# A change to a kernel

A Trainium2 kernel in raw Bass. Each change is traced through the code before it is run; then its result is given, and at the end why.

## The inputs

From the reference program:

~~~python
D_MODEL = 1024
BATCH = 1
SEQ = 512
DEPTH = 2
NORM_EPS = 1e-6
ROPE_BASE = 10000.0
RW_HEADS = 4
RW_HEAD_DIM = 64
RW_DIM = RW_HEADS * RW_HEAD_DIM
RW_DECAY_RANK = 32
RW_A_RANK = 32
RW_V_RANK = 32
RW_GATE_RANK = 64
RW_GN_EPS = 64e-5
RW_IN = 3 * RW_DIM + RW_DECAY_RANK + RW_A_RANK + RW_GATE_RANK
RET_HEADS = 4
RET_HEAD_DIM = 64
RET_DIM = RET_HEADS * RET_HEAD_DIM
RET_CHUNK = 128
RET_IN = 4 * RET_DIM
MLA_HEADS = 8
MLA_NOPE = 64
MLA_ROPE = 32
MLA_V = 64
MLA_Q_RANK = 384
MLA_KV_RANK = 256
MLA_DIM = MLA_HEADS * MLA_V
MLA_IN = MLA_Q_RANK + MLA_KV_RANK + MLA_ROPE
ATTN_BLOCK = 128
IN_DIM = RW_IN + RET_IN + MLA_IN
MIX_DIM = RW_DIM + RET_DIM + MLA_DIM
D_FF = -(-(8 * D_MODEL) // (3 * 256)) * 256
N_EVEN = (DEPTH + 1) // 2
N_ODD = DEPTH // 2
RG_WIDTH = D_MODEL
RG_HEADS = 8
RG_HEAD_DIM = RG_WIDTH // RG_HEADS
RG_CONV = 4
RG_C = 8.0
RG_CONV_LEFT = 2
SC_WIDTH = D_MODEL
SC_CONV = 3
SC_CONV_LEFT = 1
EVEN_IN = 2 * RG_WIDTH + 4 * SC_WIDTH
GLA_HEADS = 4
def setup_inputs(seed=0):
    out = dict(first_inputs(seed))
    for name, value in second_inputs(seed + 1).items():
        if name != "x":
            out[name + "_2"] = value
    return out
def setup_inputs(seed=0):
    import zlib
    import numpy as np
    out = dict(_drawn_inputs(seed))
    spreads = {}
    factors = {'rw_gn_b': 3.125,
     'rw_v0': 28.192,
     'mla_q_norm': 3.71,
     'rg_gate_b_2': 8.0,
     'rw_v1': 6.404,
     'rw_v2': 6.641}
    for name, (base, spread) in spreads.items():
        noise = np.random.default_rng([zlib.crc32(name.encode()), seed]).standard_normal(out[name].shape)
        drawn = base * np.exp(spread * noise) if base else spread * noise
        out[name] = jnp.asarray(drawn.astype(out[name].dtype))
    for name, factor in factors.items():
        out[name] = (out[name] * factor).astype(out[name].dtype)
    return out
~~~

## The kernel

This version passes the check below. Parts that the changes do not touch are left out, as marked.

~~~python
from contextlib import ExitStack
import numpy as np
import concourse.bass as bass
from concourse import mybir
ALU = mybir.AluOpType
ACT = mybir.ActivationFunctionType
F32 = mybir.dt.float32
F32R = mybir.dt.float32r
I32 = mybir.dt.int32
AX_X = mybir.AxisListType.X
P = 128
D = 1024
T = 512
NT = T // P
# ... lines 15 to 18 left out
RW_DIM = RW_H * RW_HD
# ... lines 20 to 22 left out
RW_CHUNK = 64
NC = T // RW_CHUNK
HALF_E = float(np.exp(-0.5))
RET_H = 4
# ... lines 27 to 72 left out
NCON = sum(c for _, c in CON.values())
# ... lines 74 to 259 left out
    def up(self, sem):
        self.given[id(sem)] = self.given.get(id(sem), 0) + 1
        self.sem, self.value = sem, self.given[id(sem)]
        return sem
# ... lines 264 to 266 left out
def two_blocks(nc, x_in, pos_in, slabs_in, par_in, small_in, gates_in, con_in, out):
    with ExitStack() as ctx:
# ... lines 269 to 281 left out
        arena = sb("arena", [P, 53, T])
        arena_split = nc.alloc_sbuf_tensor_at("arena_split", [P, 53, T], F32R, offset=arena_at)
        con = sb("con", [P, NCON])
# ... lines 285 to 297 left out
        def A(t, n=1):
            return arena[:, t:t + n, :]
        def R(t):
            return arena_split[:, t, :]
        def flat(t, n):
            return arena[:, t:t + n, :].rearrange("p a b -> p (a b)")
# ... lines 304 to 318 left out
        psum_ready, act_released, dve_released = sem("psum_ready"), sem("act_released"), sem("dve_released")
# ... lines 320 to 403 left out
        def finished(key):
            return book[key][0] + 1
        def bank(key):
            return banks[book[key][0] % BANKS]
        def taken(key):
            _, who, count = book[key]
            return released[who], count
        block = ctx.enter_context(nc.Block())
        @block.tensor
        def _(pe):
            cnt = Count()
            def group(key, owner):
                n = len(order)
                if n >= BANKS:
                    _, who, count = book[order[n - BANKS]]
                    pe.wait_ge(released[who], count)
                owned[owner].append(key)
                book[key] = (n, owner, len(owned[owner]))
                order.append(key)
                return banks[n % BANKS]
# ... lines 424 to 434 left out
            def product(out, weight, right, start, stop):
                pe.matmul(out, weight[0], right[0], start=start, stop=False)
                pe.matmul(out, weight[0], right[1], start=False, stop=False)
                return pe.matmul(out, weight[1], right[0], start=False, stop=stop)
            def split_gemm(key, owner, weights, rights, step=None):
                b = group(key, owner)
                for k, (w, r) in enumerate(zip(weights, rights)):
                    if step:
                        step(k)
# ... lines 444 to 451 left out
            def gemm(key, owner, out_rows, weights, rights, step=None, N=T):
                b = group(key, owner)
                for k, (w, r) in enumerate(zip(weights, rights)):
                    if step:
                        step(k)
                    mm = pe.matmul(b[out_rows, 0:N], w, r, start=(k == 0), stop=(k == len(weights) - 1))
                mm.then_inc(psum_ready, 1)
            hn_parts = parts(range(HN_HIGH, HN_HIGH + DT), range(HN_LOW, HN_LOW + DT))
            rows = slice(0, P)
            def wtiles(view, first, kt, m=P):
                return [view[:, first + k * m:first + (k + 1) * m] for k in range(kt)]
            def pair(name, keys, owners, step=None):
                for n, (key, owner) in enumerate(zip(keys, owners)):
                    split_gemm(key, owner, split_tiles(split_slab(name), n * DT * P, DT), hn_parts,
                               step if n == 0 else None)
            def parts_step(k):
                pe.wait_ge(parts_ready, cnt.next(parts_ready))
            def token_major(out, name, j, start, stop):
                high, low = split_slab(name)
                js = slice(j * P, (j + 1) * P)
                for k in range(DT):
                    ks = slice(k * 256, (k + 1) * 256)
                    mm = product(out, tuple(x[:, js] for x in hn_parts[k]), (high[:, ks], low[:, ks]),
# ... lines 475 to 479 left out
            def latent_norms(l):
# ... lines 481 to 485 left out
                gemm(("krot", l), "dve", slice(64, 96), [cst("rot_mla")[64:96, :]], [A(30)[64:96, 0, :]])
# ... lines 487 to 494 left out
            def decay_and_rate(l):
                pe.wait_ge(lora_ready, cnt.next(lora_ready))
                low_rank(l, 0, slice(0, 32))
                low_rank(l, 1, slice(32, 64))
            def mla(l):
                q96, k96 = A(0, 8), A(31, 8)
                pe.wait_ge(latent_ready, cnt.next(latent_ready))
                for n in range(2):
                    v = slab(f"q_up{l}_{n}")
                    for i in range(4):
                        hd = 4 * n + i
                        v = slab(f"q_up{l}_{n}")
                        gemm(("q", l, hd), "act", slice(0, MLA_QK), wtiles(v, i * QT * MLA_QK, QT, MLA_QK),
                             [A(25 + k)[:, 0, :] for k in range(QT)])
                lat = [A(28 + k)[:, 0, :] for k in range(KVT)]
                for hd in range(MLA_H):
                    v = slab(f"kv_up{l}")
                    gemm(("kn", l, hd), "act", slice(0, 64), wtiles(v, hd * KVT * 64, KVT, 64), lat)
                    pe.wait_ge(*taken(("q", l, hd)))
                    gemm(("qrot", l, hd), "dve", slice(64, 96), [cst("rot_mla")[64:96, :]], [q96[64:96, hd, :]])
                for j in range(NT):
# ... lines 516 to 520 left out
                units = [(hd, i) for hd in range(MLA_H) for i in range(NT)]
                for u in range(len(units) + 3):
                    if u < len(units):
# ... lines 524 to 527 left out
                        gemm(("s", l, u), "act", rows, [q96[0:MLA_QK, hd, i * P:(i + 1) * P]],
                             [k96[0:MLA_QK, hd, 0:(i + 1) * P]], N=(i + 1) * P)
                    if 0 <= u - 2 < len(units):
                        w = u - 2
                        pe.wait_ge(*taken(("s", l, w)))
                        b = group(("t", l, w), "dve")
# ... lines 534 to 537 left out
                    if 0 <= u - 3 < len(units):
# ... lines 539 to 541 left out
                        if w == 0:
                            pe.wait_ge(*taken(("vt", l, NT - 1)))
                        gemm(("pv", l, w), "dve", rows, [A(50 + w % 2)[:, 0, j * P:(j + 1) * P] for j in range(i + 1)],
                             [A(39 + j)[:, 0, hd * 64:(hd + 1) * 64] for j in range(i + 1)], N=64)
                if l:
                    gemm(("vlow", l), "act", slice(0, 32), [small[:, V1 + 32 * k:V1 + 32 * (k + 1)] for k in range(2)],
# ... lines 548 to 552 left out
                for m in range(4):
                    b = group(("ot", l, m), "act")
                    for i in range(NT):
# ... lines 556 to 558 left out
                    pe.wait_ge(*taken(("vlow", l)))
                    for hp in range(2):
                        gemm(("vgate", l, hp), "act", rows, [small[0:32, V2 + hp * P:V2 + (hp + 1) * P]],
                             [A(2)[0:32, 0, :]])
            def retention(l):
# ... lines 564 to 587 stand in the diff
                    gemm(("rss", l, hp), "act", rows, [cst("ones64")], [A(41 + hp)[:, 0, :]])
            def rwkv(l):
                pe.wait_ge(bonus_product_ready, cnt.next(bonus_product_ready))
                for hp in range(2):
                    gemm(("bonus", l, hp), "dve", rows, [cst("ones64")], [A(37 + hp)[:, 0, :]])
                pe.wait_ge(scan_inputs_ready, cnt.next(scan_inputs_ready))
                pe.wait_ge(values_ready, cnt.next(values_ready))
                for n, src in enumerate((14, 33, 35, 27)):
                    if src == 27:
                        pe.wait_ge(k_carried, cnt.next(k_carried))
                    for hp in range(2):
                        b = group(("tok", l, n, hp), "act")
                        for j in range(NT):
                            mm = pe.transpose(b[:, j * P:(j + 1) * P], A(src + hp)[:, 0, j * P:(j + 1) * P],
# ... lines 602 to 622 stand in the diff
                    for n, b in enumerate(LEVELS):
                        pe.wait_ge(lower_off_ready, cnt.next(lower_off_ready))
                        for e in range(2):
                            if n:
                                pe.wait_ge(*taken(("Xt", l, hp, n - 1, e)))
                            else:
                                pe.wait_ge(inverse_ready, cnt.next(inverse_ready))
                            bk = group(("T1", l, hp, n, e), "act")
                            for j in range(NT):
                                js = slice(j * P, (j + 1) * P)
                                mm = pe.matmul(bk[:, js], Lo[:, e, js], Xt[:, e, js], start=(j == 0), stop=(j == 3))
                            mm.then_inc(psum_ready, 1)
                        for e in range(2):
# ... lines 636 to 638 left out
                            bk = group(("Xt", l, hp, n, e), "dve")
                            for j in range(NT):
                                js = slice(j * P, (j + 1) * P)
                                mm = pe.matmul(bk[:, js], X[:, e, js], T1[:, e, js], start=(j == 0), stop=(j == 3))
                            mm.then_inc(psum_ready, 1)
                            if n < len(LEVELS) - 1:
                                bk = group(("X", l, hp, n, e), "dve")
                                for j in range(NT):
                                    js = slice(j * P, (j + 1) * P)
                                    mm = pe.matmul(bk[:, js], T1[:, e, js], X[:, e, js], start=(j == 0), stop=(j == 3))
# ... lines 649 to 651 left out
                    bk = group(("MV", l, hp), "act")
                    pe.wait_ge(*taken(("tok", l, 0, 1)))
                    for j in range(NT):
                        for e in range(2):
                            js = slice(j * P, (j + 1) * P)
                            c0 = j * P + e * 64
                            mm = pe.matmul(bk[:, c0:c0 + 64], A(51 + e)[:, 0, js], tokm(41, j, 2 * hp + e),
# ... lines 659 to 666 stand in the diff
                    mm.then_inc(psum_ready, 1)
                    pe.wait_ge(*taken(("MV", l, hp)))
                    bk = group(("U", l, hp), "act")
                    for j in range(NT):
                        for e in range(2):
                            js = slice(j * P, (j + 1) * P)
                            c0 = j * P + e * 64
                            mm = pe.matmul(bk[:, c0:c0 + 64], Xt[:, e, js], A(35 + hp)[:, 0, c0:c0 + 64],
# ... lines 675 to 684 stand in the diff
                    if c:
                        pe.wait_ge(state_ready, cnt.next(state_ready))
                        for e in range(2):
                            bk = group(("sa", l, c, e), "dve")
                            er = slice(64 * e, 64 * e + 64)
                            for hp in range(2):
                                mm = pe.matmul(bk[r, hp * 64:(hp + 1) * 64], A(25 + hp)[er, 0, cs],
                                               state[er, c * P + hp * 64:c * P + (hp + 1) * 64],
                                               start=(hp == 0), stop=(hp == 1))
                            mm.then_inc(psum_ready, 1)
                        own_scores(c)
# ... lines 696 to 722 stand in the diff
                for hp in range(2):
                    pe.wait_ge(*taken(("y", l, hp)))
                    gemm(("ymean", l, hp), "dve", rows, [cst("ones64")], [A(49 + hp)[:, 0, :]])
                for hp in range(2):
                    pe.wait_ge(y_squares_ready, cnt.next(y_squares_ready))
                    gemm(("yvar", l, hp), "act", rows, [cst("ones64")], [A(51 + hp)[:, 0, :]])
            pe.wait_ge(ones_loaded, 16)
            for l in range(DEPTH):
# ... lines 731 to 743 left out
                for n in range(2):
                    b = group(("rv", l, n), "act")
# ... lines 746 to 757 left out
                for m in range(DT // 2):
                    w = out_weights(m)
                    bk = group(("o", l, m), "dve")
                    held.append((bk, w))
                    for k in MIX_ORDER[:-2]:
                        if m == 0:
                            parts_step(k)
                        product(bk[:, :], w[k], mix[k], k == MIX_ORDER[0], False)
                for m, (bk, w) in enumerate(held):
                    for k in MIX_ORDER[-2:]:
                        if m == 0:
                            parts_step(k)
                        mm = product(bk[:, :], w[k], mix[k], False, k == MIX_ORDER[-1])
# ... lines 771 to 800 left out
            for m in range(2):
                w = split_tiles(split_slab(f"even_out{m}"), 0, 2 * DT)
                bk = group(("eo", m), "act")
                held.append((bk, w))
                for k in EVEN_ORDER[:-2]:
                    if m == 0:
                        parts_step(k)
                    product(bk[:, :], w[k], mix[k], k == EVEN_ORDER[0], False)
            for m, (bk, w) in enumerate(held):
                for k in EVEN_ORDER[-2:]:
                    if m == 0:
                        parts_step(k)
                    mm = product(bk[:, :], w[k], mix[k], False, k == EVEN_ORDER[-1])
# ... lines 814 to 831 left out
            for n in range(4):
                for jj in range(2):
                    b = group(("gv", n, jj), "act")
# ... lines 835 to 844 left out
            def gla_scores(hd):
                pe.wait_ge(gla_inputs_ready, cnt.next(gla_inputs_ready))
                for d in range(2):
                    b = group(("gs", hd, d), "dve")
                    for j in range(NT):
                        js = slice(j * P, (j + 1) * P)
                        mm = pe.matmul(b[:, js], gla_t(hd, d, 2)[:, js], gla_t(hd, d, 1)[:, js], start=(j == 0), stop=(j == NT - 1))
                    mm.then_inc(psum_ready, 1)
                for d in range(2):
                    b = group(("gkt", hd, d), "act")
                    for j in range(NT):
                        js = slice(j * P, (j + 1) * P)
                        mm = pe.transpose(b[:, js], gla_t(hd, d, 0)[:, js], cst("ident"))
# ... lines 858 to 874 stand in the diff
                    pe.wait_ge(*taken(("gkv", hd, d, GLA_PARTS[-1])))
                for eh in range(2):
                    b = group(("go", hd, eh), "act")
                    for j in range(NT):
                        js = slice(j * P, (j + 1) * P)
                        pe.matmul(b[:, js], gv(j)[:, hd * 256 + eh * P:hd * 256 + (eh + 1) * P], A(GLA_PT + hd % 2)[:, 0, js],
                                  start=(j == 0), stop=False)
                    for n in range(1, NC):
                        for d in range(2):
                            c = n if d == 0 else NC - 1 - n
                            s = gla_state(hd, d, n)
                            mm = pe.matmul(b[:, c * 64:(c + 1) * 64], s[:, eh * P:(eh + 1) * P],
                                           gla_t(hd, d, 1)[:, c * 64:(c + 1) * 64], start=False,
                                           stop=(n == NC - 1 and d == 1))
# ... lines 889 to 903 left out
            for m in range(DT // 2):
                w = split_tiles(split_slab(f"odd_out{m // 2}"), (m % 2) * DT * P, DT)
                bk = group(("oo", m), "act")
                held.append((bk, w))
                for k in range(DT - 2):
                    if m == 0:
                        parts_step(k)
                    product(bk[:, :], w[k], mix[k], k == 0, False)
            for m, (bk, w) in enumerate(held):
                for k in range(DT - 2, DT):
                    if m == 0:
                        parts_step(k)
                    mm = product(bk[:, :], w[k], mix[k], False, k == DT - 1)
# ... lines 917 to 921 left out
        def _(act):
            cnt = Count()
            f = act.activation
            def copy_out(key, dst, rows=slice(0, P), n=T, scale=1.0, func=ACT.Copy):
                act.wait_ge(psum_ready, finished(key))
                b = bank(key)
                f(dst, b[rows, 0:n], func, scale=scale).then_inc(cnt.up(act_released), 1)
# ... lines 929 to 935 left out
            def deviation(key, t, n, eps=0):
                act.wait_ge(psum_ready, finished(key))
                b = bank(key)
# ... lines 939 to 951 left out
            def high(dst, src):
                f(R(dst), src, ACT.Copy).then_inc(cnt.up(high_ready), 1)
# ... lines 954 to 959 left out
            for l in range(DEPTH):
# ... lines 961 to 973 left out
                praw = flat(47, 4)
# ... lines 975 to 988 left out
                copy_out(("kr", l), A(30)[64:96, 0, :], rows=slice(64, 96))
# ... lines 990 to 1023 left out
                for n, (dst, bias) in enumerate(((25, "w0"), (29, "a0"))):
                    for hp in range(2):
                        act.wait_ge(psum_ready, finished(("z", l, n, hp)))
                        b = bank(("z", l, n, hp))
                        f(A(dst + hp)[:, 0, :], b[:, :], ACT.Sigmoid, bias=pr(f"{bias}{l}", hp)).then_inc(cnt.up(act_released), 1)
# ... lines 1029 to 1068 left out
                for n in range(4):
                    for hp in range(2):
                        dst = A((41, 43, 45, 47)[n], 2).rearrange("p a (j d) -> p (a j) d", d=RW_DIM)
# ... lines 1072 to 1075 left out
                for hp in range(2):
# ... lines 1077 to 1089 left out
                    dst = A(31, 2).rearrange("p a (j d) -> p (a j) d", d=RW_DIM)
                    f(dst[:, :, hp * P:(hp + 1) * P], b[:, :].rearrange("p (j d) -> p j d", d=P), ACT.Copy).then_inc(cnt.up(act_released), 1)
                for k in MIX_ORDER[0:4]:
                    high(MIX_HIGH[k], A(k)[:, 0, :])
                act.wait_ge(*taken(("sa", l, NC - 1, 1)))
# ... lines 1095 to 1224 left out
            for n in range(4):
# ... lines 1226 to 1230 left out
                for jj in range(2):
                    act.wait_ge(psum_ready, finished(("gv", n, jj)))
                    b = bank(("gv", n, jj))
                    dst = A(8 + 4 * jj, 4).rearrange("p (i a) d -> p i (a d)", i=2)
# ... lines 1235 to 1280 left out
        def _(dve):
# ... lines 1282 to 1297 left out
            def invert(key, t):
                dve.wait_ge(*taken(key))
# ... lines 1300 to 1310 left out
            def low(dst, src, high):
                dve.wait_ge(high_ready, cnt.next(high_ready))
                tt(R(dst), src, R(high).bitcast(F32), SUB).then_inc(cnt.up(parts_ready), 1)
# ... lines 1314 to 1338 left out
            def residual(key, slab_of, gained=False):
                acc = A(51)[:, 0, :]
                for m in range(DT + 1):
                    if m < DT:
                        prepare(slab_of(m))
                        dve.wait_ge(psum_ready, finished(key(m)))
                        b = bank(key(m))
                        tt(h[:, m, :], h[:, m, :], b[:, :], ADD).then_inc(cnt.up(dve_released), 1)
# ... lines 1347 to 1357 left out
            for l in range(DEPTH):
# ... lines 1359 to 1362 left out
                if l == 0:
# ... lines 1364 to 1373 left out
                    for n in range(2):
                        ang = trig[:, 2 * n, :]
                        o, _ = CON["inv_freq"]
                        ts(ang, posf, con[:, o + n:o + n + 1], None, MUL).then_inc(cnt.up(dve_done), 1)
# ... lines 1378 to 1393 left out
                for m in range(RW_PA):
# ... lines 1395 to 1398 left out
                    dst = A(10 + m)[:, 0, :]
                    ts(dst, praw[:, o + 1:o + 513], omu[:, l, m:m + 1], None, MUL).then_inc(cnt.up(dve_done), 1)
                    dve.wait_ge(cnt.sem, cnt.value)
                    stt(dst, praw[:, o:o + T], pr(f"mu{l}", m), dst, MUL, ADD).then_inc(cnt.up(praw_used), 1)
# ... lines 1403 to 1406 left out
                b = bank(("krot", l))
                kr, tmp = A(30)[64:96, 0, :], A(5)[64:96, 0, :]
                tt(tmp, b[64:96, :], sin_m[64:96], MUL).then_inc(cnt.up(dve_released), 1)
# ... lines 1410 to 1422 left out
                for i in range(4):
                    dve.wait_ge(psum_ready, finished(("rrot", l, i)))
                    b = bank(("rrot", l, i))
                    x, tmp = A(17 + i)[:, 0, :], A(4 + i)[:, 0, :]
                    tt(tmp, b[:, :], sin_r, MUL).then_inc(cnt.up(dve_released), 1)
# ... lines 1428 to 1463 left out
                for hd in range(MLA_H):
                    dve.wait_ge(psum_ready, finished(("qrot", l, hd)))
                    b = bank(("qrot", l, hd))
                    q, tmp = A(hd)[64:96, 0, :], A(50 + hd % 3)[64:96, 0, :]
                    tt(tmp, b[64:96, :], sin_m[64:96], MUL).then_inc(cnt.up(dve_released), 1)
# ... lines 1469 to 1477 left out
                for u in range(MLA_H * NT + 3):
                    if u < MLA_H * NT:
                        i = u % NT
                        dve.wait_ge(psum_ready, finished(("s", l, u)))
                        b = bank(("s", l, u))
# ... lines 1483 to 1489 left out
                    if 0 <= w < MLA_H * NT:
                        n = (w % NT + 1) * P
                        dve.wait_ge(psum_ready, finished(("t", l, w)))
                        b = bank(("t", l, w))
                        if w >= 2:
                            dve.wait_ge(psum_ready, finished(("pv", l, w - 2)))
                        cp(A(50 + w % 2)[:, 0, 0:n], b[:, 0:n]).then_inc(cnt.up(dve_released), 1)
                        dve.reciprocal(stat[:, 3, w:w + 1], stat[:, 2, w:w + 1]).then_inc(cnt.up(dve_done), 1)
                    w = u - 3
                    if w >= 0:
                        hd, i = w // NT, w % NT
                        if u >= MLA_H * NT:
                            dve.wait_ge(cnt.sem, cnt.value)
                        dve.wait_ge(psum_ready, finished(("pv", l, w)))
                        b = bank(("pv", l, w))
                        ts(A(43 + i)[:, 0, hd * 64:(hd + 1) * 64], b[:, 0:64], stat[:, 3, w:w + 1], None,
                                      MUL).then_inc(cnt.up(dve_released), 1)
# ... lines 1507 to 1516 left out
                def keys():
                    for hp in range(2):
                        a = A(29 + hp)[:, 0, :]
                        dve.wait_ge(*taken(("z", l, 1, hp)))
                        ts(A(37 + hp)[:, 0, :], a, pr(f"k_a{l}", hp), oka[:, l, hp:hp + 1], MUL, ADD).then_inc(cnt.up(dve_done), 1)
                        dve.wait_ge(cnt.sem, cnt.value)
                        tt(k_(hp), k_(hp), A(37 + hp)[:, 0, :], MUL).then_inc(cnt.up(dve_done), 1)
                        tt(a, a, A(31 + hp)[:, 0, :], MUL).then_inc(cnt.up(dve_done), 1)
                        dve.wait_ge(cnt.sem, cnt.value)
                        stt(A(37 + hp)[:, 0, :], r_(hp), pr(f"r_k{l}", hp), k_(hp), MUL, MUL).then_inc(cnt.up(bonus_product_ready if hp else dve_done), 1)
                def decayed():
# ... lines 1528 to 1531 left out
                    tt(A(29, 2), A(29, 2), A(35, 2), MUL).then_inc(cnt.up(dve_done), 1)
                    tt(A(10, 2), A(10, 2), A(27, 2), MUL).then_inc(cnt.up(r_decayed), 1)
                    dve.wait_ge(k_decayed, cnt.next(k_decayed))
                    dve.wait_ge(cnt.sem, cnt.value)
                    for hp in range(2):
                        end = decay_end[:, hp, :, None].broadcast_to((P, NC, RW_CHUNK))
# ... lines 1538 to 1556 stand in the diff
                    y = A(39 + hp)[:, 0, :]
                    tt(y, y, A(hp)[:, 0, :], MUL).then_inc(cnt.up(dve_done), 1)
                    dve.wait_ge(cnt.sem, cnt.value)
                    tt(A(2 + hp)[:, 0, :], y, A(23 + hp)[:, 0, :], MUL).then_inc(cnt.up(mix_ret_ready if hp else dve_done), 1)
                dve.wait_ge(values_ready, cnt.next(values_ready))
                for hp in range(2):
                    dve.wait_ge(psum_ready, finished(("bonus", l, hp)))
                    b = bank(("bonus", l, hp))
                    tt(A(37 + hp)[:, 0, :], b[:, :], v_(hp), MUL).then_inc(cnt.up(dve_released), 1)
                prepare(f"out{l}_0")
                def bc(name):
                    return cst(name)[:, None, :].broadcast_to((P, NT, P))
                def four(ap):
                    return ap.rearrange("p (j t) -> p j t", t=P)
                for hp in range(2):
                    Xt, X = A(23, 2), A(21, 2)
                    for e in range(2):
                        dve.wait_ge(psum_ready, finished(("N", l, hp, e)))
                        b = bank(("N", l, hp, e))
                        tt(four(Xt[:, e, :]), four(b[:, :]), bc("upper_pair"), MUL).then_inc(cnt.up(dve_released), 1)
                        dve.wait_ge(*taken(("L", l, hp, e)))
                        tt(four(X[:, e, :]), four(A(17 + e)[:, 0, :]), bc("lower_pair"), MUL).then_inc(cnt.up(dve_done), 1)
                    dve.wait_ge(cnt.sem, cnt.value)
                    for e in range(2):
                        tt(four(X[:, e, :]), four(X[:, e, :]), bc("ident"), ADD).then_inc(cnt.up(dve_done), 1)
                        tt(four(Xt[:, e, :]), four(Xt[:, e, :]), bc("ident"), ADD).then_inc(cnt.up(inverse_ready), 1)
                    for e in range(2):
                        dve.wait_ge(psum_ready, finished(("M", l, hp, e)))
                        b = bank(("M", l, hp, e))
                        tt(four(A(51 + e)[:, 0, :]), four(b[:, :]), bc("upper_strict"), MUL).then_inc(cnt.up(dve_released), 1)
                    for n in range(len(LEVELS)):
                        for e in range(2):
                            for which, M in (("Xt", Xt), ("X", X))[:1 if n == len(LEVELS) - 1 else 2]:
                                if n:
                                    dve.wait_ge(*taken((which, l, hp, n - 1, e)))
                                dve.wait_ge(psum_ready, finished((which, l, hp, n, e)))
                                b = bank((which, l, hp, n, e))
                                tt(M[:, e, :], M[:, e, :], b[:, :], ADD).then_inc(cnt.up(dve_released), 1)
                state = flat(14, 3)
# ... lines 1596 to 1606 stand in the diff
                        for e in range(2):
                            dve.wait_ge(psum_ready, finished(("sa", l, c, e)))
                            b = bank(("sa", l, c, e))
                            by_pair = lambda x: x[r, j, :].rearrange("p (a e d) -> p a e d", a=2, e=2)[:, :, e, :]
                            tt(by_pair(SA), b[r, 0:P].rearrange("p (a d) -> p a d", a=2), by_pair(U), ADD).then_inc(cnt.up(dve_released), 1)
                        dve.wait_ge(cnt.sem, cnt.value)
                        cp(stat[:, 0, 0:1], stat[:, 1, 0:1]).then_inc(cnt.up(state_input_ready), 1)
                        own_scores(c)
                    else:
                        cp(SA[r, j, :], U[r, j, :]).then_inc(cnt.up(state_input_ready), 1)
                    if c < NC - 1:
                        dve.wait_ge(psum_ready, finished(("st", l, c)))
                        b = bank(("st", l, c))
                        new = state[:, (c + 1) * P:(c + 2) * P]
                        if c:
                            old = state[:, c * P:(c + 1) * P]
                            for hp in range(2):
                                hs = slice(hp * 64, hp * 64 + 64)
                                ins = stt(new[:, hs], old[:, hs], decay_end[:, hp, c:c + 1], b[:, hs], MUL, ADD)
                                if hp:
                                    ins.then_inc(cnt.up(dve_released), 1)
                                else:
                                    ins.then_inc(cnt.up(dve_done), 1)
                        else:
                            cp(new, b[:, 0:P]).then_inc(cnt.up(dve_released), 1)
                        dve.wait_ge(cnt.sem, cnt.value)
                        cp(stat[:, 0, 0:1], stat[:, 1, 0:1]).then_inc(cnt.up(state_ready), 1)
                        if c == 0:
                            own_scores(0)
                for k in MIX_ORDER[0:6]:
                    low(k, A(k)[:, 0, :], MIX_HIGH[k])
                for hp in range(2):
                    dve.wait_ge(psum_ready, finished(("ymean", l, hp)))
                    b = bank(("ymean", l, hp))
                    y = A(49 + hp)[:, 0, :]
                    stt(y, b[:, :], -1.0 / RW_HD, y, MUL, ADD).then_inc(cnt.up(dve_released), 1)
# ... lines 1643 to 1658 left out
                for half in range(2):
                    for j in range(half * FH, (half + 1) * FH):
                        prepare(f"gu{l}_{j}")
                        dve.wait_ge(psum_ready, finished(("up", l, j)))
                        b = bank(("up", l, j))
# ... lines 1664 to 1666 left out
                        tt(A(2 + j % 2)[:, 0, :], A(j % 2)[:, 0, :], b[:, :], MUL).then_inc(cnt.up(dve_released), 1)
# ... lines 1668 to 1672 left out
                    if half == 0:
                        for m in range(DT):
                            prepare(f"down{l}_{m}_0")
                            dve.wait_ge(psum_ready, finished(("down", l, m, 0)))
                            b = bank(("down", l, m, 0))
                            tt(h[:, m, :], h[:, m, :], b[:, :], ADD).then_inc(cnt.up(dve_released), 1)
# ... lines 1679 to 1683 left out
            xa, xg = flat(16, 3)[:, 0:T + 3], flat(16, 3)[:, T + 3:2 * T + 5]
# ... lines 1685 to 1689 left out
            def gated(m):
# ... lines 1691 to 1699 left out
                for d in range(2):
# ... lines 1701 to 1704 left out
                    step = slice(None) if d == 0 else slice(None, None, -1)
                    dve.tensor_tensor_scan(A(50 + d)[:, 0, step], rg_a(d)[:, step], i[:, step], 0.0,
# ... lines 1707 to 1711 left out
            for m in range(DT):
# ... lines 1713 to 1722 left out
                b = bank(("gc", m))
                dve.wait_ge(*taken(("xb", m)))
                tt(xg[:, 1:1 + T], b[:, :], A(23)[:, 0, :], MUL).then_inc(cnt.up(dve_released), 1)
# ... lines 1726 to 1734 left out
                b = bank(("gb", m))
                tt(yb, b[:, :], c, MUL).then_inc(cnt.up(dve_released), 1)
# ... lines 1737 to 1758 left out
            def gla_inputs(hd):
                for d in range(2):
# ... lines 1761 to 1764 left out
                    ts(z, b[:, :], pr("b_gate", d * GLA_H + hd), 0.0, ADD, MAX).then_inc(cnt.up(dve_released), 1)
                    dve.wait_ge(cnt.sem, cnt.value)
                    tt(z, z, g, SUB).then_inc(cnt.up(gla_min_ready), 1)
            def gla_cum(hd):
                for d in range(2):
# ... lines 1770 to 1773 left out
                    step = slice(None) if d == 0 else slice(None, None, -1)
                    dve.tensor_tensor_scan(g[:, step], cst("carry"), cum[:, step], 0.0, MUL, ADD).then_inc(cnt.up(gla_cum_ready), 1)
# ... lines 1776 to 1788 left out
            def gla_states(hd):
# ... lines 1790 to 1796 left out
                tt(f4(pt), f4(b[:, :]), bc4("upper"), MUL).then_inc(cnt.up(dve_released), 1)
                dve.wait_ge(psum_ready, finished(("gs", hd, 1)))
                b = bank(("gs", hd, 1))
                tt(f4(backward), f4(b[:, :]), bc4("lower"), MUL).then_inc(cnt.up(dve_released), 1)
                dve.wait_ge(cnt.sem, cnt.value)
                tt(pt, pt, backward, ADD).then_inc(cnt.up(gla_pt_ready), 1)
                for parts in (GLA_PARTS[0:2], GLA_PARTS[2:4]):
                    kv = {}
                    for steps in parts:
                        for d in range(2):
                            dve.wait_ge(psum_ready, finished(("gkv", hd, d, steps)))
# ... lines 1808 to 1810 left out
                    for step in sorted({step for steps in parts for step in steps}):
                        dve.wait_ge(cnt.sem, cnt.value)
                        for d in range(2):
# ... lines 1814 to 1820 left out
                            if last:
                                ins.then_inc(cnt.up(dve_released), 1)
# ... lines 1823 to 1870 left out
        def _(pool):
            cnt = Count()
            pool.wait_ge(con_loaded, 16)
            for l in range(DEPTH):
# ... lines 1875 to 1900 left out
                for hp in range(2):
                    pool.wait_ge(*taken(("L", l, hp, 1)))
# ... lines 1903 to 1910 left out
        def _(sp):
# ... lines 1912 to 1916 left out
            sp.dma_start(con[:, 0:FIRST_CON], con_in[:, 0:FIRST_CON]).then_inc(ones_loaded, 16)
            at = 0
            for n, (name, cols) in enumerate(plan):
# ... lines 1920 to 1930 left out
                if n == 2:
                    sp.dma_start(con[:, FIRST_CON:], con_in[:, FIRST_CON:]).then_inc(con_loaded, 16)
# ... lines 1933 to 1962 left out
~~~

## The check

Each version is built for the chip and then run in the instruction-level simulator with its race detector on. The run must end, and the outputs must be finite and agree with the reference within bounds. A version can fail by a data race, a semaphore race, a deadlock, NaN or inf, wrong values, a read of memory that it has not written, or a refusal by the build. The simulator fills memory that was never written with NaN and refuses most reads of bytes that still belong to an earlier tile. The race detector takes semaphore waits and drains, with what follows from them, as order. Queue order serves between TensorE's matmuls and transposes, except in the row-tile case below; on another engine it does not order a compute instruction's write after an earlier compute instruction's read, whatever the distance. It also counts as data races, when nothing orders them, two engines on one PSUM bank and 32-partition quadrant, reads included; two matmuls from different row tiles of one tiling mode into one bank and quadrant; and two Pool instructions in which different Q7 cores both read or both write the same 16 partitions, the cores being counted from each operand's start partition. A wait on an engine's compute instruction covers its earlier compute instructions. Most reads of SBUF or PSUM bytes last written under another tensor's name are refused, padding included.

## Change 1, to the kernel above

~~~diff
--- before.py
+++ after.py
@@ -564,24 +564,24 @@
                 for hp in range(2):
                     if hp == 0:
                         pe.wait_ge(ret_rope_ready, cnt.next(ret_rope_ready))
-                    for e in range(2):
-                        r = slice(64 * e, 64 * e + 64)
-                        for j in range(NT):
+                    for j in range(NT):
+                        for e in range(2):
+                            r = slice(64 * e, 64 * e + 64)
                             gemm(("rs", l, 2 * hp + e, j), "dve", rows, [A(19 + hp)[r, 0, j * P:(j + 1) * P]],
                                  [A(17 + hp)[r, 0, j * P:T]], N=T - j * P)
                 for hp in range(2):
                     b = group(("ry", l, hp), "act")
-                    for e in range(2):
-                        off = 0
-                        for j in range(NT):
+                    off = 0
+                    for j in range(NT):
+                        n = T - j * P
+                        for e in range(2):
                             hd = 2 * hp + e
                             pe.wait_ge(*taken(("rs", l, hd, j)))
-                            n = T - j * P
                             pt = flat(43 + 5 * hp, 5)[:, e * 1280 + off:e * 1280 + off + n]
                             mm = pe.matmul(b[64 * e:64 * e + 64, j * P:T],
                                            flat(21, 2)[:, j * RW_DIM + hd * 64:j * RW_DIM + (hd + 1) * 64], pt,
                                            start=(j == 0), stop=(j == NT - 1))
-                            off += n
+                        off += n
                     mm.then_inc(psum_ready, 1)
                 for hp in range(2):
                     pe.wait_ge(*taken(("ry", l, hp)))
@@ -602,21 +602,21 @@
                                               cst("ident"))
                         mm.then_inc(psum_ready, 1)
                 Af, Bf, Kf, Rf = 33, 29, 12, 10
-                def gram(key, owner, left, right, hp, e):
-                    b = group(key, owner)
-                    r = slice(64 * e, 64 * e + 64)
+                def gram(name, owner, left, right, hp):
+                    pair_of = [group((name, l, hp, e), owner) for e in range(2)]
                     for j in range(NT):
-                        mm = pe.matmul(b[:, j * P:(j + 1) * P], A(left + hp)[r, 0, j * P:(j + 1) * P],
-                                       A(right + hp)[r, 0, j * P:(j + 1) * P], start=(j == 0), stop=(j == NT - 1))
-                    mm.then_inc(psum_ready, 1)
+                        for e, b in enumerate(pair_of):
+                            r = slice(64 * e, 64 * e + 64)
+                            mm = pe.matmul(b[:, j * P:(j + 1) * P], A(left + hp)[r, 0, j * P:(j + 1) * P],
+                                           A(right + hp)[r, 0, j * P:(j + 1) * P], start=(j == 0), stop=(j == NT - 1))
+                            if j == NT - 1:
+                                mm.then_inc(psum_ready, 1)
                 def tokm(t, j, hd):
                     return flat(t, 2)[:, j * RW_DIM + hd * 64:j * RW_DIM + (hd + 1) * 64]
                 for hp in range(2):
-                    for e in range(2):
-                        gram(("L", l, hp, e), "act", Af, Bf, hp, e)
-                        gram(("N", l, hp, e), "dve", Bf, Af, hp, e)
-                    for e in range(2):
-                        gram(("M", l, hp, e), "dve", Kf, Af, hp, e)
+                    gram("L", "act", Af, Bf, hp)
+                    gram("N", "dve", Bf, Af, hp)
+                    gram("M", "dve", Kf, Af, hp)
                     if hp == 0:
                         low_rank(l, 2, slice(64, 128))
                     Xt, X, Lo, T1 = A(23, 2), A(21, 2), A(19, 2), A(49, 2)
@@ -659,8 +659,8 @@
                                            start=(j == 0 and e == 0), stop=(j == 3 and e == 1))
                     mm.then_inc(psum_ready, 1)
                     bk = group(("WT", l, hp), "act")
-                    for e in range(2):
-                        for j in range(NT):
+                    for j in range(NT):
+                        for e in range(2):
                             js = slice(j * P, (j + 1) * P)
                             mm = pe.matmul(bk[64 * e:64 * e + 64, js], tokm(43, j, 2 * hp + e), Xt[:, e, js],
                                            start=(j == 0), stop=(j == 3))
@@ -675,10 +675,11 @@
                                            start=(j == 0 and e == 0), stop=(j == 3 and e == 1))
                     mm.then_inc(psum_ready, 1)
                 state = flat(14, 3)
-                own = [(name, left, hp, e) for hp in range(2) for e in range(2) for name, left in (("RB", Bf), ("RK", Kf))]
-                def own_scores(n):
-                    name, left, hp, e = own[n]
-                    gram((name, l, hp, e), "dve", left, Rf, hp, e)
+                own = [(name, left, hp) for hp in range(2) for name, left in (("RB", Bf), ("RK", Kf))]
+                def own_scores(c):
+                    if c % 2 == 0:
+                        name, left, hp = own[c // 2]
+                        gram(name, "dve", left, Rf, hp)
                 for c in range(NC):
                     j, r = c // 2, slice(64 * (c % 2), 64 * (c % 2) + 64)
                     cs = slice(c * 64, (c + 1) * 64)
@@ -696,27 +697,33 @@
                     pe.wait_ge(state_input_ready, cnt.next(state_input_ready))
                     if c < NC - 1:
                         bk = group(("st", l, c), "dve")
-                        for e in range(2):
-                            for hp in range(2):
+                        for hp in range(2):
+                            for e in range(2):
                                 hd = 2 * hp + e
                                 o = bk[64 * e:64 * e + 64, hp * 64:(hp + 1) * 64]
-                                mm = pe.matmul(o, tokm(45, j, hd)[r], tokm(27, j, hd)[r], start=(hp == 0), stop=False)
+                                pe.matmul(o, tokm(45, j, hd)[r], tokm(27, j, hd)[r], start=(hp == 0), stop=False)
+                            for e in range(2):
+                                hd = 2 * hp + e
+                                o = bk[64 * e:64 * e + 64, hp * 64:(hp + 1) * 64]
                                 mm = pe.matmul(o, tokm(47, j, hd)[r], tokm(41, j, hd)[r], start=False, stop=(hp == 1))
                         mm.then_inc(psum_ready, 1)
                     if c == 0:
                         own_scores(0)
                 for hp in range(2):
                     bk = group(("y", l, hp), "act")
+                    both = [(e, slice(64 * e, 64 * e + 64), 2 * hp + e) for e in range(2)]
                     for e in range(2):
-                        er, hd = slice(64 * e, 64 * e + 64), 2 * hp + e
                         pe.wait_ge(*taken(("RB", l, hp, e)))
                         pe.wait_ge(*taken(("RK", l, hp, e)))
-                        for j in range(NT):
-                            js = slice(j * P, (j + 1) * P)
+                    for j in range(NT):
+                        js = slice(j * P, (j + 1) * P)
+                        for e, er, hd in both:
                             pe.matmul(bk[er, js], tokm(27, j, hd), A(17 + 2 * hp + e)[:, 0, js], start=(j == 0), stop=False)
+                        for e, er, hd in both:
                             pe.matmul(bk[er, js], tokm(41, j, hd), A(21 + 2 * hp + e)[:, 0, js], start=False, stop=False)
-                        for c in range(1, NC):
-                            cs = slice(c * 64, (c + 1) * 64)
+                    for c in range(1, NC):
+                        cs = slice(c * 64, (c + 1) * 64)
+                        for e, er, hd in both:
                             mm = pe.matmul(bk[er, cs], state[er, c * P + hp * 64:c * P + (hp + 1) * 64],
                                            A(Rf + hp)[er, 0, cs], start=False, stop=(c == NC - 1))
                     mm.then_inc(psum_ready, 1)
@@ -858,17 +865,19 @@
                     mm.then_inc(psum_ready, 1)
                 if hd >= 2:
                     gla_squares(hd - 2)
+                for d in range(2):
+                    pe.wait_ge(*taken(("gkt", hd, d)))
                 for steps in GLA_PARTS:
-                    for d in range(2):
-                        pe.wait_ge(*taken(("gkt", hd, d)))
-                        b = group(("gkv", hd, d, steps), "dve")
-                        for i, step in enumerate(steps):
+                    ways = [group(("gkv", hd, d, steps), "dve") for d in range(2)]
+                    for i, step in enumerate(steps):
+                        for d, b in enumerate(ways):
                             c = step if d == 0 else NC - 1 - step
                             j, r = c // 2, slice(64 * (c % 2), 64 * (c % 2) + 64)
                             mm = pe.matmul(b[:, i * 256:(i + 1) * 256], A(GLA_KT + d)[r, 0, j * P:(j + 1) * P],
                                            gv(j)[r, hd * 256:(hd + 1) * 256], start=(i == 0),
                                            stop=(i == len(steps) - 1))
-                        mm.then_inc(psum_ready, 1)
+                            if i == len(steps) - 1:
+                                mm.then_inc(psum_ready, 1)
             def gla_outputs(hd):
                 pe.wait_ge(gla_pt_ready, cnt.next(gla_pt_ready))
                 for d in range(2):
@@ -1538,19 +1547,20 @@
                         chunked = lambda t: A(t + hp)[:, 0, :].rearrange("p (c t) -> p c t", t=RW_CHUNK)
                         tt(chunked(35), chunked(29), end, MUL).then_inc(cnt.up(scan_inputs_ready if hp else dve_done), 1)
                 o, _ = CON["decay"]
-                for hd in range(RET_H):
+                for hp in range(2):
                     off = 0
                     for j in range(NT):
                         n = T - j * P
-                        dve.wait_ge(psum_ready, finished(("rs", l, hd, j)))
-                        b = bank(("rs", l, hd, j))
-                        dst = flat(43 + 5 * (hd // 2), 5)[:, (hd % 2) * 1280 + off:(hd % 2) * 1280 + off + n]
-                        tt(dst, b[:, 0:n], con[:, o + hd * T:o + hd * T + n], MUL).then_inc(cnt.up(dve_released), 1)
+                        for hd in (2 * hp, 2 * hp + 1):
+                            dve.wait_ge(psum_ready, finished(("rs", l, hd, j)))
+                            b = bank(("rs", l, hd, j))
+                            dst = flat(43 + 5 * hp, 5)[:, (hd % 2) * 1280 + off:(hd % 2) * 1280 + off + n]
+                            tt(dst, b[:, 0:n], con[:, o + hd * T:o + hd * T + n], MUL).then_inc(cnt.up(dve_released), 1)
                         off += n
-                    if hd == 1:
+                        if hp == 1 and j == 1:
+                            keys()
+                    if hp == 0:
                         removal_key()
-                    if hd == 2:
-                        keys()
                 decayed()
                 for hp in range(2):
                     invert(("rss", l, hp), hp)
@@ -1596,11 +1606,14 @@
                 U = A(31, 2).rearrange("p a (j d) -> p (a j) d", d=RW_DIM)
                 SA = A(27, 2).rearrange("p a (j d) -> p (a j) d", d=RW_DIM)
                 dve.wait_ge(*taken(("U", l, 1)))
-                def own_scores(n):
-                    hp, e, name, to = n // 4, n // 2 % 2, ("RB", "RK")[n % 2], (17, 21)[n % 2]
-                    dve.wait_ge(psum_ready, finished((name, l, hp, e)))
-                    b = bank((name, l, hp, e))
-                    tt(four(A(to + 2 * hp + e)[:, 0, :]), four(b[:, :]), bc("upper"), MUL).then_inc(cnt.up(dve_released), 1)
+                def own_scores(c):
+                    if c % 2:
+                        return
+                    hp, name, to = c // 4, ("RB", "RK")[c // 2 % 2], (17, 21)[c // 2 % 2]
+                    for e in range(2):
+                        dve.wait_ge(psum_ready, finished((name, l, hp, e)))
+                        b = bank((name, l, hp, e))
+                        tt(four(A(to + 2 * hp + e)[:, 0, :]), four(b[:, :]), bc("upper"), MUL).then_inc(cnt.up(dve_released), 1)
                 for c in range(NC):
                     j, r = c // 2, slice(64 * (c % 2), 64 * (c % 2) + 64)
                     if c:
~~~

### Trace

1. The hunks, in order.
 - Retention, PE: the `rs` groups and the `ry` matmuls run j outside e. `off` now advances once per j.
 - `gram`: takes a name, opens two banks (e=0, 1) and alternates row halves. The group order L0,N0,L1,N1,M0,M1 becomes L0,L1,N0,N1,M0,M1.
 - WT: j outside e.
 - `own_scores`, PE: one pair on each even c.
 - `st` and `y`: e innermost.
 - `gkv`: both `gkt` waits first, two banks open, d innermost.
 - DVE: `rs` drained in hp, j, hd order, with `removal_key` and `keys` re-placed.
 - DVE `own_scores`: pairs on even c.

2. `rs` counts. PE opens (hp0: j0e0, j0e1, j1e0, ... j3e1), then hp1. `book[key]` holds the owner's ordinal, so DVE must release in that order. DVE runs `for hp`, `for j`, `for hd in (2 * hp, 2 * hp + 1)`: the same order, 16 releases. `removal_key()` came after 8 releases (hd==1) and still does. `keys()` came after 12 (hd==2); hp1 with j==1 also gives 8+4 = 12. Any wait inside either function therefore meets the same number of freed banks. In `keys`, the printed lines add nothing to `dve_released`.

3. `rs` data. The offsets are 0, 512, 896, 1152, total 1280 per head; the head half is `(hd % 2) * 1280`, and 2560 columns fill five tiles. PE reads `e * 1280 + off` with the same off, since `off += n` sits outside e. Does `keys` touch the head-3 bytes now written before it? Those lie in tiles 50 to 52; the printed body names 29, 31, 37 and the r and k tiles. The definitions of `r_` and `k_` are left out, but `A(10, 2)` is the decayed r and 12 is Kf, so no overlap shows. Could an older reader of tiles 45 to 47 still be active, now that head 1 is written after the second `rs` rather than the fifth? PE's `ot` work precedes `rs` on its queue, and the Trainium skill's TensorE page says matmuls complete in program order, so PE readers are covered by `psum_ready`. ACT lines there are left out; nothing printed shows an access that conflicts.

4. `rs` row tiles. Successive groups alternate partitions 0-63 and 64-127, but each has its own bank. A bank's next user passes `pe.wait_ge(released[who], count)` first, so no two row tiles meet unordered in one bank.

5. `ry` and WT. The contraction is the full 128 partitions; e chooses output partitions 0-63 or 64-127. `start=(j == 0)` clears the bits of that e's own quadrants only, as the PSUM page of the Trainium skill measures. Trip j0: e0 clears quadrants 0-1, e1 clears 2-3; j1..j3 add within each. For `ry`, j1 writes columns 128:512, whose bits j0 set, so it accumulates as before. The final increment is on the last matmul, e=1, j=3.

6. `gram` increments. `finished(key)` is the group index plus one, so increments must come in group order. At j==3 the loop increments for e0, then e1; L0 is index n, L1 n+1, N0 n+2. They match. Owners: ACT's list still has L0, L1; DVE's has N0, N1, M0, M1, and the DVE body drains N0, N1, then M0, M1. DVE's `taken(("L", l, hp, e))` waits sit between, and ACT can serve both L banks before N finishes. The two matmul streams use different row tiles in different banks. A cycle from opening both banks first would need the release that the second `group()` of a pair waits for to depend on the first group; that release is of the group BANKS earlier. The value of BANKS is left out, but two live groups with several banks do not depend on one another; `held` alone already keeps more than one bank open.

7. `own_scores` schedule. PE: c0 RB hp0, c2 RK hp0, c4 RB hp1, c6 RK hp1, from `own[c // 2]`. DVE: `c // 4` gives 0,0,1,1; `c // 2 % 2` gives RB, RK, RB, RK. Same. PE order at c=2 is sa0, sa1, RK0, RK1, st2; DVE's is sa0, sa1, the state-input signal, RK0, RK1, st2. At c=0 PE has st0, then RB; DVE calls `own_scores(0)` after `state_ready`. Release order holds.

8. Does the earlier pairing overwrite live tiles? A18 is now written at c=0 (formerly 2), A22 at c=2 (3), A20 at c=4 (6), A24 at c=6 (7). They held L, X, Lo, Xt. `dve.wait_ge(*taken(("U", l, 1)))` precedes all of it; U follows every T1, Xt and WT read on PE, and the T1 steps waited for Pool's `lower_off_ready`. That line closes the reuse. Left operands 29, 12 and right operand 10 are read inside the old span c=0..7.

9. Odd c loses a DVE op. Is the pair of writes to `stat[:, 0, 0:1]` still ordered? At c=1: the signal copy, then two `stt`, then `dve.wait_ge(cnt.sem, cnt.value)` on `dve_released`, which covers the earlier copy; then the `state_ready` copy. At c=2 the sa adds follow, with their wait, before the next one. At c=7 there is no further copy in the loop; the `low` calls depend on `high_ready`, not on the removed op.

10. `st`. All matmuls of one c share row half r. hp0: e0 start, e1 start, e0 add, e1 add. hp1: columns 64:128 have clear bits, so the first overwrites, the second adds. c=0 and c=6 behave alike; the increment is on the last.

11. `y`. Each e has its own quadrants. j0 starts e0 and e1; the RK matmul adds to RB on the same columns; c=1..7 adds at 64c. The K=64 state matmuls use row half e into column half e, so among them different row tiles never share a quadrant. Waits on RB and RK for both e stand before the first read; SA for c=7 is covered by PE's `state_input_ready` wait in that trip.

12. `gkv`. d0 uses c=step and d1 uses 7-step, opposite parity, hence opposite row halves, but in separate banks. Parity among the steps of one bank rests on GLA_PARTS, left out; the sequence into each bank is unchanged. Key order is still steps then d, and the increments go d0 then d1. Moving the d=1 `gkt` wait up needs ACT to drain it without this head's `gkv`; the ACT lines are left out, and no printed line ties them.

13. Weighing. No printed line yields an unordered access, an ordinal mismatch or a bit-clearing error. The riskiest new accesses are the earlier score writes to A18 and A22, closed by `taken(("U", l, 1))`; next come the earlier writes to tiles 45 to 47, where ACT lines are unseen. The forecast is that the version passes.

Verdict before the run: it passes the check (chance of passing: 88 in 100).

### Result

The version passed the check. It also gave the right result on a Trainium2 chip.

## Why change 1 passed

A near version failed with a data race:

~~~text
RaceCondition: Single-core race (core 0)
READ(arena) without proper synchronization with prior op WRITE(arena) which is DVE instruction #500, but this READ is only synchronized with DVE instructions through #499.
Prior Instruction I-14391 : DVE TensorTensor wait:S[psum_ready]>=295 out=[dt.float32@arena_set+12288:[[27136, 128], [1, 512]]] in=[dt.float32@bank6_set:[[512, 128], [1, 512]], dt.float32@con_set+642:[[4770, 128], [0, 4], [1, 128]]] op=AluOpType.mult  update:S[dve_released]++1
[cut]
~~~

From that version to this one:

~~~diff
--- before.py
+++ after.py
@@ -1607,9 +1607,12 @@
                 SA = A(27, 2).rearrange("p a (j d) -> p (a j) d", d=RW_DIM)
                 dve.wait_ge(*taken(("U", l, 1)))
-                def own_scores(n):
-                    hp, e, name, to = n // 4, n % 2, ("RB", "RK")[n // 2 % 2], (17, 21)[n // 2 % 2]
-                    dve.wait_ge(psum_ready, finished((name, l, hp, e)))
-                    b = bank((name, l, hp, e))
-                    tt(four(A(to + 2 * hp + e)[:, 0, :]), four(b[:, :]), bc("upper"), MUL).then_inc(cnt.up(dve_released), 1)
+                def own_scores(c):
+                    if c % 2:
+                        return
+                    hp, name, to = c // 4, ("RB", "RK")[c // 2 % 2], (17, 21)[c // 2 % 2]
+                    for e in range(2):
+                        dve.wait_ge(psum_ready, finished((name, l, hp, e)))
+                        b = bank((name, l, hp, e))
+                        tt(four(A(to + 2 * hp + e)[:, 0, :]), four(b[:, :]), bc("upper"), MUL).then_inc(cnt.up(dve_released), 1)
                 for c in range(NC):
                     j, r = c // 2, slice(64 * (c % 2), 64 * (c % 2) + 64)
~~~

The rule comes from the code: `taken(key)` returns the key's ordinal among groups of its owner, so it names the right DVE instruction only if DVE releases in the order in which PE opens.

The place most at risk is `pe.wait_ge(*taken(("RK", l, hp, e)))` before `y`. From c=6 PE opens seven DVE groups: two `sa`, RK e0, RK e1, `st`, then two `sa` for c=7. RK e1 is the fourth. In the passing version DVE's `if c % 2:` / `return` and `for e in range(2):` drain both RK banks at c=6, so the fourth release is RK e1's write.

The near version's DVE drained one key per call: at c=6 only RK e0, then `st` as fourth release, the two `sa` of c=7, and RK e1 seventh. PE's wait for four was met by `st`. Its `state_input_ready` wait at c=7 reached only the copy just before the late write. That fits the message: synchronized through #499, race with #500. The write's offset 12288 is 24 × 512, which is A(24), hp 1, e 1 of RK. The message cuts off the reader; it is likely a `y` matmul on `A(21 + 2 * hp + e)`. Earlier late drains were covered by later `state_input_ready` waits.

The trace in hindsight. The forecast was right. Step 7 decided it: it compared PE's and DVE's order at c=0 and c=2, `sa0, sa1, RK0, RK1, st2`, and found that release order holds. That is exactly the agreement the near version broke. Step 11 named the RB and RK waits but did not tie them to ordinals; step 7 supplies that.

No step misjudges an order, but one phrase of step 5 is wrong for WT: "j1..j3 add within each" holds for `ry` only. Each j of WT writes its own columns `js`, whose bits j0 left clear, so those matmuls overwrite; the result is the same as before. The recounts agree: 8 and 12 `rs` releases, tiles 50 to 52 and 45 to 47, and the moved writes to A18, A22, A20 and A24.

Steps 3 and 12 rested on left-out ACT lines, and step 6 on the unseen value of BANKS. The pass settles those doubts for the simulator, and the chip gave the right result. Step 13 ranked the tile reuse highest; the near run shows the ordinal match was the sharper risk.

To carry over. When groups are reordered on the producer and waits use a per-owner ordinal, list both engines' sequences across whole trips, including the other groups in between, and check the last item, which no later wait covers.
